# A change to a kernel

A Trainium2 kernel in raw Bass. Each change is traced through the code before it is run; then its result is given, and at the end why.

## The inputs

From the reference program:

~~~python
D_MODEL = 1024
BATCH = 1
SEQ = 256
DEPTH = 1
ATT_HEADS = 8
ATT_HEAD_DIM = 64
ATT_WIDTH = ATT_HEADS * ATT_HEAD_DIM
MOBA_BLOCK = 256
MOBA_TOPK = 3
MOBA_QBLOCK = 16
ROPE_THETA = 10000.0
HGRN_HEADS = 4
HGRN_KEY_DIM = 128
HGRN_VAL_DIM = 128
HGRN_FDIM = HGRN_HEADS * HGRN_KEY_DIM
HGRN_VDIM = HGRN_HEADS * HGRN_VAL_DIM
HGRN_CHUNK = 64
N_EXPERTS = 32
TOP_K = 4
D_EXPERT = 1024
SWIGLU_LIMIT = 7.0
SWIGLU_ALPHA = 1.702
MOE_BLOCK = 128
RMS_EPS = 1e-6
NEG = -1e30
IN_WIDTHS = [ATT_WIDTH, ATT_WIDTH, ATT_WIDTH,
             HGRN_FDIM, HGRN_FDIM, HGRN_VDIM, HGRN_VDIM,
             D_MODEL, D_MODEL]
D_IN = sum(IN_WIDTHS)
IN_SPLITS = list(np.cumsum(IN_WIDTHS)[:-1].tolist())
kernel_name = 'hybrid_moba_hgrn2_moe_block'
_drawn_inputs = setup_inputs
def setup_inputs(seed: int = 0) -> dict:
    key = jax.random.key(seed)
    ks = jax.random.split(key, 16)
    f32 = jnp.float32
    nrm = lambda k, shape, s: jax.random.normal(k, shape, f32) * s
    return {
        'x': jax.random.normal(ks[0], (BATCH, SEQ, D_MODEL), f32),
        'norm1_w': 1.0 + nrm(ks[1], (DEPTH, D_MODEL), 0.02),
        'w_in': nrm(ks[2], (DEPTH, D_MODEL, D_IN), D_MODEL ** -0.5),
        'moba_up': nrm(ks[3], (DEPTH, ATT_WIDTH, D_MODEL), ATT_WIDTH ** -0.5),
        'hgrn_lb_logits': nrm(ks[4], (DEPTH + 1, HGRN_FDIM), 0.1),
        'hgrn_norm_w': 1.0 + nrm(ks[5], (DEPTH, HGRN_VDIM), 0.02),
        'hgrn_up': nrm(ks[6], (DEPTH, HGRN_VDIM, D_MODEL), HGRN_VDIM ** -0.5),
        'w_out': nrm(ks[7], (DEPTH, D_MODEL, D_MODEL), D_MODEL ** -0.5),
        'norm2_w': 1.0 + nrm(ks[8], (DEPTH, D_MODEL), 0.02),
        'router_w': nrm(ks[9], (DEPTH, D_MODEL, N_EXPERTS), D_MODEL ** -0.5),
        'router_b': nrm(ks[10], (DEPTH, N_EXPERTS), 0.01),
        'w_gate_up': nrm(ks[11], (DEPTH, N_EXPERTS, D_MODEL, 2 * D_EXPERT), D_MODEL ** -0.5),
        'b_gate_up': nrm(ks[12], (DEPTH, N_EXPERTS, 2 * D_EXPERT), 0.01),
        'w_down': nrm(ks[13], (DEPTH, N_EXPERTS, D_EXPERT, D_MODEL), D_EXPERT ** -0.5),
        'b_down': nrm(ks[14], (DEPTH, N_EXPERTS, D_MODEL), 0.01),
        'final_norm_w': 1.0 + nrm(ks[15], (D_MODEL,), 0.02),
    }
def setup_inputs(seed=0):
    import zlib
    import numpy as np
    out = dict(_drawn_inputs(seed))
    spreads = {}
    factors = {'hgrn_lb_logits': 3.13,
     'hgrn_norm_w': 2.697,
     'b_gate_up': 8.0,
     'b_down': 8.0,
     'final_norm_w': 2.867}
    for name, (base, spread) in spreads.items():
        noise = np.random.default_rng([zlib.crc32(name.encode()), seed]).standard_normal(out[name].shape)
        drawn = base * np.exp(spread * noise) if base else spread * noise
        out[name] = __import__('jax').numpy.asarray(drawn.astype(out[name].dtype))
    for name, factor in factors.items():
        out[name] = (out[name] * factor).astype(out[name].dtype)
    return out
~~~

## The kernel

This version passes the check below. Parts that the changes do not touch are left out, as marked.

~~~python
import concourse.bass as bass
from concourse import mybir
from contextlib import ExitStack
F32 = mybir.dt.float32
F32R = mybir.dt.float32r
I32 = mybir.dt.int32
ALU = mybir.AluOpType
ACT = mybir.ActivationFunctionType
AX = mybir.AxisListType
P = 128
T = 256
TT = T // P
D = 1024
KD = D // P
HEADS, DH = 8, 64
GH, GK = 4, 128
CHUNK = 64
E = 32
TOPK = 4
CAP = 64
ROUNDS = T // CAP
DE = 1024
LIMIT, ALPHA = 7.0, 1.702
EPS = 1e-6
NEG = -1e30
BANKS = 8
SLOTS = 8
SCALE = DH ** -0.5
GROUP = 512
RING = 3
QA, KA, VA, QB, FB, IB, GB, GA0, GA1, GB0, GB1 = range(11)
LEVELS = [6, 5, 4, 3, 2, 1, 0]
NMASK = 7
DIAG = 6
LOADS = [FB, QB, QA, KA, VA, IB, GB, GA0, GA1, GB0, GB1, "mu", "hu", "wo0", "wo1"]
GATES = [("g0", GB, 0), ("g1", GB, 1)] + [(f"ga{j}", GA0 + j // 2, j % 2) for j in range(4)] + \
    [(f"gb{j}", GB0 + j // 2, j % 2) for j in range(4)]
PIECES = [(FB, 1, "dve", ("C", 0), None), (QB, 0, "dve", ("C", 1), None), (QB, 1, "dve", ("C", 0), "f1")] + \
    [(QA, j, "dve", ("A", j), None) for j in range(2)] + [(KA, j, "pool", ("B", j), None) for j in range(2)] + \
    [(VA, j, "dve", ("A", j), "qa1") for j in range(2)] + [(IB, j, "pool", ("B", j), "ka1") for j in range(2)] + \
    [(what, j, "dve", ("A", j), "va1" if n < 2 else GATES[n - 2][0]) for n, (_, what, j) in enumerate(GATES)] + \
    [("mu", j, "pool", ("Q", j), f"gb{2 + j // 2}") for j in range(4)] + \
    [("hu", j, "dve", ("Q", j), f"mu{j}") for j in range(4)] + \
    [("wo1", j, "dve", ("A", j), f"hu{2 * j + 1}") for j in range(2)]
AT_PIECE = {(p[0], p[1]): n for n, p in enumerate(PIECES)}
def lo_done(what, j):
    n = AT_PIECE[what, j]
    who = PIECES[n][2]
    return who, sum(1 for p in PIECES[:n + 1] if p[2] == who)
def bank_units():
    u = [("rows", "dve")] + [(f"xT{tt}{j}", "dve") for tt in range(TT) for j in range(2)]
    u += [("f0", "act"), ("f1", "act"), ("q0", "dve"), ("q1", "dve")]
    u += [("qa0", "act"), ("qa1", "act"), ("ka0", "act"), ("ka1", "act")]
    u += [("D", "dve"), ("X", "dve"), ("L6", "dve"), ("va0", "act"), ("L5", "dve"), ("L4", "dve"), ("va1", "act")]
    u += [("L3", "dve"), ("L2", "dve"), ("ib0", "act"), ("L1", "dve"), ("L0", "dve"), ("ib1", "act")]
    u += [("qT0", "act"), ("qT1", "act"), ("kT0", "act"), ("kT1", "act")]
    fill = ["g0", "g1", "ga0", "ga1", "ga2", "ga3", "gb0", "gb1", "gb2", "gb3"]
    for h in range(HEADS):
        u += [(f"sc{h}", "dve"), (fill[h], "act")] if h else [(fill[0], "act"), ("sc0", "dve")]
        if h >= 1:
            u += [(f"pT{h - 1}", "act")]
    u += [("o0", "act"), ("o1", "act"), (fill[8], "act"), ("pT7", "act"), ("ms0", "act"), ("ms1", "act")]
    u += [("ya0", "act"), ("ya1", "act"), (fill[9], "act")]
    u += [(f"mu{j}", "dve") for j in range(4)] + [(f"hu{j}", "dve") for j in range(4)]
    u += [(n, "dve") for n in ("wo00", "wo10", "wo01", "wo11", "h2T00", "h2T01", "rt0", "h2T10", "h2T11", "rt1", "rt", "pos", "all",
                              "wT")]
    return u
UNITS = bank_units()
AT_UNIT = {name: n for n, (name, _) in enumerate(UNITS)}
def drained(name):
    n = AT_UNIT[name]
    who = UNITS[n][1]
    return who, sum(1 for _, w in UNITS[:n + 1] if w == who)
class Steps:
    def __init__(self, eng, own):
        self.eng, self.own, self.count, self.last = eng, own, {}, None
    def did(self, ins, sem=None, by=1):
        sem = self.own if sem is None else sem
        key = sem.name
        self.count[key] = self.count.get(key, 0) + by
        ins.then_inc(sem, by)
        self.last = (sem, self.count[key])
    def settle(self):
        self.eng.wait_ge(*self.last)
def hybrid_block(nc, A, out):
    ctx = ExitStack()
    with ctx:
        def sb(name, shape, dt=F32):
            return ctx.enter_context(nc.sbuf_tensor(name, shape, dt))
        def sem(name):
            return ctx.enter_context(nc.semaphore(name))
        with ExitStack() as early:
            def over(name, pages, dt=F32R):
                return early.enter_context(nc.sbuf_tensor(name, [P, 1024 * pages], dt))[:]
# ... lines 95 to 108 left out
        with ExitStack() as later:
            later.enter_context(nc.sbuf_tensor("skip_m0", [P, 1024 * 9 + 768], F32))
            pick = later.enter_context(nc.sbuf_tensor("pick", [P, 256], F32R))[:].rearrange("p (f g s) -> p f g s", f=2, g=2)
            later.enter_context(nc.sbuf_tensor("skip_m8", [P, 1024], F32))
            bias_parts = later.enter_context(nc.sbuf_tensor("bias_parts", [P, 1024], F32R))[:]
        XN = sb("XN", [P, TT, D])
        M = sb("M", [P, 12 * 1024])
        S = sb("S", [P, SLOTS, 4096])
        X = sb("X", [P, TT, D])
        CST = sb("CST", [P, 1152])
        MSK = sb("MSK", [P, NMASK, CHUNK], I32)
        ROWS = sb("ROWS", [32, P])
        COLS = sb("COLS", [P, 32])
        SMALL = sb("SMALL", [P, 640])
# ... lines 123 to 129 left out
        SF = S[:].rearrange("p s n -> p (s n)")
        wr8 = [S[:, SLOTS - RING + s, :].rearrange("p (k n) -> p k n", k=KD) for s in range(RING)]
        wr4 = [S[:, SLOTS - RING + s, :].rearrange("p (k n) -> p k n", k=4) for s in range(RING)]
        def page(n, c=1):
            return SF[:, 1024 * n:1024 * (n + c)]
        qraw, kraw, rt1, rt2 = page(0), page(1), page(2), page(3)
        qs, kf, bcum, sgq = page(4), page(5), page(6), page(7)
        PT = page(4, 3).rearrange("p (h c) -> p h c", h=HEADS)
        DD = [page(8), page(9)]
        KQ = [page(10), page(11)]
        KX = page(12)
        logf = page(13)
        AT = page(14).rearrange("p (b h t) -> p b h t", b=2, h=GH)
        CT = page(15)[:, 0:512].rearrange("p (h t) -> p h t", h=GH)
        gT, oT, sq, rms = page(9), page(12), page(13), page(8)
        def mpage(n, c=1):
            return M[:, 1024 * n:1024 * (n + c)]
        QKT = mpage(0, 2).rearrange("p (a j t) -> p a j t", a=2, j=4)
        qT, kT = QKT[:, 0], QKT[:, 1]
        VI = mpage(2, 2).rearrange("p (a t n) -> p a t n", a=2, t=TT)
        va, ib = VI[:, 0], VI[:, 1]
        mixT = mpage(2, 2).rearrange("p (k t) -> p k t", k=KD)
        HT = mpage(4, 2).rearrange("p (k t) -> p k t", k=KD)
        HT1 = mpage(8, 2).rearrange("p (k t) -> p k t", k=KD)
        SM = mpage(6)[:, 0:768].rearrange("p (b c) -> p b c", b=2)
        reset = mpage(7)
        gaT, gbT = mpage(8, 2), mpage(10, 2)
        RW = mpage(6)[:, 0:KD * E].rearrange("p (k e) -> p k e", k=KD)
        RB = mpage(6)[:, 256:256 + E]
        lgT = mpage(6)[0:E, 512:512 + T]
        bias_raw = mpage(8)
        DN_B = mpage(8)[0:E, :]
        FW = mpage(11)
        hTe = mpage(0).rearrange("p (k s) -> p k s", k=KD)
        Y = mpage(1)
        gate, up = mpage(2)[:, 0:512], mpage(2)[:, 512:1024]
        sg, act = mpage(3)[:, 0:512], mpage(3)[:, 512:1024]
        actT = mpage(4)[:, 0:512].rearrange("p (c s) -> p c s", c=4)
        selT = mpage(4)[:, 512:768]
# ... lines 169 to 171 left out
        KEPT = sb("KEPT", [P, D])
        kept = [KEPT[:], mpage(10), mpage(5), mpage(6)]
        def h3(ap):
            return ap.rearrange("p (h t) -> p h t", h=GH)
# ... lines 176 to 186 left out
        CM = SMALL[:, 110:111]
# ... lines 188 to 196 left out
        CMI = sb("CMI", [1, 1], I32)
        def hi_part(where):
            buf, j = where
            if buf == "Q":
                return hi_a[:, 1024 * j:1024 * j + 1024].rearrange("p (k n) -> p k n", k=4)
            return {"A": hi_a, "B": hi_b, "C": hi_c}[buf][:, 2048 * j:2048 * j + 2048].rearrange("p (k n) -> p k n", k=KD)
        def raw_part(what, j, lo=False):
            s, kn = LOADS.index(what) % RING, 4 if what in ("mu", "hu") else KD
            whole = w_lo[s].rearrange("p (k n) -> p k n", k=kn) if lo else (wr4 if kn == 4 else wr8)[s]
            return whole[:, :, 256 * j:256 * j + 256]
        PS = [ctx.enter_context(nc.psum_tensor(f"PS{b}", [P, 512], F32)) for b in range(BANKS)]
# ... lines 208 to 210 left out
        def bank(name):
            return PS[AT_UNIT[name] % BANKS]
# ... lines 213 to 217 left out
        bank_filled = sem("bank_filled")
        drained_by = {"act": sem("drained_by_act"), "dve": sem("drained_by_dve")}
        act_step, dve_step, pool_step = sem("act_step"), sem("dve_step"), sem("pool_step")
        pool_ready = sem("pool_ready")
        eps_ready, root_ready, xn_ready = sem("eps_ready"), sem("root_ready"), sem("xn_ready")
        f_ready, logf_ready, sgq_ready = sem("f_ready"), sem("logf_ready"), sem("sgq_ready")
# ... lines 224 to 231 left out
        osq_ready, rms_ready, sig_ready, yb_ready, mix_ready = (
            sem(n) for n in ("osq_ready", "rms_ready", "sig_ready", "yb_ready", "mix_ready"))
        res_ready, root2_ready, xn2_ready = sem("res_ready"), sem("root2_ready"), sem("xn2_ready")
        lgmax_ready, lgexp_ready, mask_ready, wts_ready, rounds_ready = (
            sem(n) for n in ("lgmax_ready", "lgexp_ready", "mask_ready", "wts_ready", "rounds_ready"))
        ss3_ready, root3_ready, out_ready, out_stored = (
            sem(n) for n in ("ss3_ready", "root3_ready", "out_ready", "out_stored"))
        ident_loaded = sem("ident_loaded")
        hi_ready, lo_ready = sem("hi_ready"), {"dve": sem("lo_ready_dve"), "pool": sem("lo_ready_pool")}
        hT_hi_ready, hT_lo_ready = sem("hT_hi_ready"), sem("hT_lo_ready")
        mix_hi_ready, mix_lo_ready = sem("mix_hi_ready"), sem("mix_lo_ready")
        ya_lo_ready, o_ready, o_hi_ready = sem("ya_lo_ready"), sem("o_ready"), sem("o_hi_ready")
        first_loaded, cst_loaded, router_loaded = sem("first_loaded"), sem("cst_loaded"), sem("router_loaded")
        slot_loaded = [sem(f"slot_loaded{s}") for s in range(SLOTS)]
        kept_loaded, last_loaded = sem("kept_loaded"), sem("last_loaded")
        weights_used = sem("weights_used")
        selw_ready = sem("selw_ready")
        sel_ready, selT_filled, selT_drained = sem("sel_ready"), sem("selT_filled"), sem("selT_drained")
        gath_filled, hTe_ready = sem("gath_filled"), sem("hTe_ready")
        gu_filled, gu_drained = sem("gu_filled"), sem("gu_drained")
        gate_ready, sigm_ready, act_ready = sem("gate_ready"), sem("sigm_ready"), sem("act_ready")
        up_ready = sem("up_ready")
        actT_filled, actT_ready = sem("actT_filled"), sem("actT_ready")
        y_filled, y_ready, moe_done = sem("y_filled"), sem("y_ready"), sem("moe_done")
        def filled(eng, name):
            eng.wait_ge(bank_filled, AT_UNIT[name] + 1)
        def wait_drained(eng, name):
            who, n = drained(name)
            eng.wait_ge(drained_by[who], n)
# ... lines 261 to 265 left out
        for g in range(11):
            load_src[g] = wi[:, :, g * GROUP:(g + 1) * GROUP]
        last_unit = {FB: "f1", QB: "q1", QA: "qa1", KA: "ka1", VA: "va1", IB: "ib1", GB: "g1", GA0: "ga1",
                     GA1: "ga3", GB0: "gb1", GB1: "gb3", "mu": "mu3", "hu": "hu3", "wo0": "wo10", "wo1": "wo11"}
        wgu = A["w_gate_up"].rearrange("l e (s p k) n -> (l e) s p (k n)", p=P, k=2)
# ... lines 271 to 273 left out
        def form_lo(eng, tensor_tensor, what, j):
            n = AT_PIECE[what, j]
            eng.wait_ge(hi_ready, n + 1)
            tensor_tensor(raw_part(what, j, lo=True), raw_part(what, j), hi_part(PIECES[n][3]),
                          ALU.subtract).then_inc(lo_ready[PIECES[n][2]], 1)
        block = ctx.enter_context(nc.Block())
        @block.sync
        def _(sp):
# ... lines 282 to 284 left out
            def load(e, m, slot=None):
                e, s, slot = e + m // 6, m % 6, (m - 1) % SLOTS if slot is None else slot
                src = wgu[e, s] if s < 4 else wdn[e, s - 4]
                if len(src.shape) == 3:
                    src = src[0]
                sp.dma_start(S[:, slot, :], src).then_inc(slot_loaded[slot], 16)
            def keep(k):
                sp.dma_start(kept[k], wgu[1, 2, :, 1024 * k:1024 * k + 1024]).then_inc(kept_loaded, 16)
            for n, what in enumerate(LOADS):
# ... lines 294 to 309 left out
                if n == 1:
                    sp.dma_start(CST[:, 128:], A["cst"][:, 128:]).then_inc(cst_loaded, 16)
                    sp.dma_start(MSK[:], A["lmask"].rearrange("p (m t) -> p m t", t=CHUNK)).then_inc(lmask_loaded, 16)
            filled(sp, "hu3")
            for m in (2, 3, 5):
# ... lines 315 to 323 left out
            def used(q, m):
                i, s = q * 4 + m // 6, m % 6
                if s == 5:
                    sp.wait_ge(y_filled, i + 1)
                elif s == 3:
                    sp.wait_ge(gu_filled, i * 2 + 2)
                else:
                    sp.wait_ge(weights_used, i * 4 + min(s, 3) + 1)
            def load_four(q, e, stop=24):
                for m in range(stop):
                    used(q, m - SLOTS)
                    load(e, m)
# ... lines 336 to 354 left out
        def _(pool):
            st = Steps(pool, pool_step)
            st.did(nc.gpsimd.memset(reset, 1.0))
            st.settle()
            nc.gpsimd.memset(reset.rearrange("p (c t) -> p c t", t=CHUNK)[:, :, 0:1], 0.0).then_inc(pool_ready, 1)
            nc.gpsimd.memset(page(14), 0.0).then_inc(pool_ready, 1)
            pool.wait_ge(cst_loaded, 16)
            for raw, units, done in ((qraw, "qa", q_roped), (kraw, "ka", k_roped)):
# ... lines 363 to 383 left out
        def _(se):
# ... lines 385 to 387 left out
            with nc.allow_non_contiguous_dma(reason="8-byte pieces, once"):
                se.dma_start(n2w.rearrange("p (s k) -> p s k", k=2),
                             A["norm2_w"].rearrange("l (s p k) -> p (l s) k", p=P, k=2)).then_inc(n2w_loaded, 16)
            def root(dst, src, scale):
                return nc.scalar.activation(dst, src, ACT.Sqrt, bias=eps, scale=scale)
            se.wait_ge(eps_ready, 1)
# ... lines 394 to 400 left out
            st.did(nc.scalar.activation(lbd, lbd, ACT.Exp), lb_ready)
            def copy_out(name, dst, src=None):
                filled(se, name)
                st.did(nc.scalar.copy(dst, bank(name)[:] if src is None else src), drained_by["act"])
            def round_hi(what, j):
                n = AT_PIECE[what, j]
                if PIECES[n][4]:
                    filled(se, PIECES[n][4])
                m = LOADS.index(what)
                se.wait_ge(w_loaded[m % RING], 16 * (m // RING + 1))
                st.did(nc.scalar.copy(hi_part(PIECES[n][3]), raw_part(what, j)), hi_ready)
# ... lines 412 to 430 left out
            def decays(n):
                lv = LEVELS[n]
                h = 1 << lv
                d4 = DD[n % 2].rearrange("p (b f t) -> p b f t", f=2, t=h)
                se.wait_ge(diff_ready, n + 1)
                nc.scalar.activation(d4[:, :, 0, :], d4[:, :, 0, :], ACT.Exp, scale=-1.0)
                st.did(nc.scalar.activation(d4[:, :, 1, :], d4[:, :, 1, :], ACT.Exp), decay_ready)
            se.wait_ge(dec_in_ready, 1)
            bl = h3(bcum)[:, :, CHUNK - 1:T:CHUNK]
            st.did(nc.scalar.activation(dec.rearrange("p (c h) -> p h c", c=2), bl[:, :, 1:3], ACT.Exp), dec_ready)
            decays(0)
            se.wait_ge(dx_ready, 1)
            dx = h3(KX)[:, :, CHUNK:3 * CHUNK]
            st.did(nc.scalar.activation(dx, dx, ACT.Exp), dx_exp)
            decays(1)
            copy_out("qa0", qraw[:, 0:512])
            copy_out("qa1", qraw[:, 512:1024])
            for j in range(2):
                round_hi(VA, j)
            copy_out("ka0", kraw[:, 0:512])
            copy_out("ka1", kraw[:, 512:1024])
            decays(2)
            for j in range(2):
                round_hi(IB, j)
            copy_out("va0", va[:, 0, :])
            decays(3)
            decays(4)
            copy_out("va1", va[:, 1, :])
            decays(5)
            decays(6)
            for j in range(2):
                round_hi(GB, j)
            copy_out("ib0", ib[:, 0, :])
            copy_out("ib1", ib[:, 1, :])
            for name, dst in (("qT0", qT), ("qT1", qT), ("kT0", kT), ("kT1", kT)):
                j = int(name[2])
                copy_out(name, dst[:, 2 * j:2 * j + 2, :].rearrange("p a t -> p (a t)"))
            gates = [("g0", gT, 0), ("g1", gT, 1)] + [(f"ga{j}", gaT, j) for j in range(4)] + \
                [(f"gb{j}", gbT, j) for j in range(4)]
            def gate_out(n):
                name, dst, j = gates[n]
                copy_out(name, dst[:, 512 * j:512 * j + 512])
            def exps(h):
                se.wait_ge(smax_ready, h + 1)
                s = SM[:, h % 2, :]
                nc.scalar.activation(s[:, 0:128], s[:, 0:128], ACT.Exp, bias=nmx[:, 2 * h:2 * h + 1], scale=SCALE,
                                     accum_out=rsum[:, 2 * h:2 * h + 1])
                st.did(nc.scalar.activation(s[:, 128:384], s[:, 128:384], ACT.Exp, bias=nmx[:, 2 * h + 1:2 * h + 2],
                                            scale=SCALE, accum_out=rsum[:, 2 * h + 1:2 * h + 2]), exp_ready)
# ... lines 480 to 494 left out
            for dst, src in ((RW.rearrange("p (s k) e -> p s (k e)", k=2),
                              A["router_w"].rearrange("l (s p k) e -> p (l s) (k e)", p=P, k=2)),
                             (RB, A["router_b"].to_broadcast([P, E]))):
                se.dma_start(dst, src).then_inc(router_loaded, 16)
            for j in range(2):
                filled(se, f"ms{j}")
# ... lines 501 to 529 left out
            for x in range(4):
                se.dma_start(bias_raw[E * x:E * x + E, :], b_gu[x % 2]).then_inc(bias_loaded, 16)
            se.dma_start(FW, A["final_norm_w"].unsqueeze(0).to_broadcast([P, D])).then_inc(moe_small_loaded, 16)
            for n in range(2):
                for tt in range(TT):
# ... lines 535 to 554 left out
            def expert(i, b):
                for half in range(2):
                    se.wait_ge(gate_ready, 2 * i + half + 1)
                    c = slice(256 * half, 256 * half + 256)
                    nc.scalar.activation(sg[:, c], gate[:, c], ACT.Sigmoid, scale=ALPHA).then_inc(sigm_ready, 1)
            def drain_y(i, b):
                se.wait_ge(y_filled, i + 1)
                rows = slice(64 * b, 64 * b + 64)
                nc.scalar.copy(Y[rows, 0:512], multi[0:64, :])
                nc.scalar.copy(Y[rows, 512:1024], multi[64:128, :]).then_inc(y_ready, 1)
            def pair(p):
                expert(p * 2, 0)
                drain_y(p * 2, 0)
                expert(p * 2 + 1, 1)
                se.wait_ge(selT_filled, p + 1)
                nc.scalar.copy(selT, multi[:, 0:T]).then_inc(selT_drained, 1)
                drain_y(p * 2 + 1, 1)
# ... lines 572 to 603 left out
        def _(ve):
            st = Steps(ve, dve_step)
            v = nc.vector
            def drain(name, ins):
                st.did(ins, drained_by["dve"])
            st.did(v.memset(eps, EPS), eps_ready)
# ... lines 610 to 620 left out
            def weighted_T(name, tt, j, w, dst):
                filled(ve, name)
                drain(name, v.tensor_tensor(dst[:, 4 * j:4 * j + 4, P * tt:P * tt + P],
                                            bank(name)[:].rearrange("p (k t) -> p k t", k=4),
                                            w[:, 4 * j:4 * j + 4].unsqueeze(2).to_broadcast([P, 4, P]), ALU.mult))
# ... lines 626 to 633 left out
            def lo(what, j):
                form_lo(ve, v.tensor_tensor, what, j)
# ... lines 636 to 655 left out
            for j in range(2):
                ve.wait_ge(sgq_ready, j + 1)
                c = slice(512 * j, 512 * j + 512)
                drain(f"q{j}", v.tensor_tensor(qs[:, c], bank(f"q{j}")[:], sgq[:, c], ALU.mult))
            ve.wait_ge(drained_by["dve"], st.count[drained_by["dve"].name])
            st.did(v.tensor_scalar(SMALL[:, 608:609], eps, 1.0, None, ALU.mult), qk_ready)
            ve.wait_ge(logf_ready, 1)
            ve.wait_ge(pool_ready, 1)
            st.did(v.tensor_tensor_scan(bcum[:], reset, logf[:], 0.0, ALU.mult, ALU.add), dec_in_ready)
            st.settle()
            def differences(n):
                lv = LEVELS[n]
                h = 1 << lv
                if n >= 2:
                    ve.wait_ge(kq_ready, n - 1)
                if lv == 6:
                    d4 = DD[n % 2].rearrange("p (b f t) -> p b f t", f=2, t=h)
                    b4 = bcum.rearrange("p (b f t) -> p b f t", f=2, t=h)
                    v.tensor_tensor(d4[:, :, 0, :], b4[:, :, 0, :], b4[:, :, 0, h - 1:h].to_broadcast([P, 8, h]),
                                    ALU.subtract)
                    st.did(v.tensor_copy(d4[:, :, 1, :], b4[:, :, 1, :]), diff_ready)
                else:
                    n_b = 1024 // (2 * h)
                    d3 = DD[n % 2].rearrange("p (b t) -> p b t", t=2 * h)
                    b3 = bcum.rearrange("p (b t) -> p b t", t=2 * h)
                    st.did(v.tensor_tensor(d3, b3, b3[:, :, h - 1:h].to_broadcast([P, n_b, 2 * h]), ALU.subtract),
                           diff_ready)
            def factors(n):
                lv = LEVELS[n]
                h = 1 << lv
                ve.wait_ge(decay_ready, n + 1)
                if n >= 2:
                    filled(ve, f"L{LEVELS[n - 2]}")
                kq4, d4, k4, q4 = (a.rearrange("p (b f t) -> p b f t", f=2, t=h)
                                   for a in (KQ[n % 2], DD[n % 2], kf, qs))
                v.tensor_tensor(kq4[:, :, 0, :], k4[:, :, 0, :], d4[:, :, 0, :], ALU.mult)
                st.did(v.tensor_tensor(kq4[:, :, 1, :], q4[:, :, 1, :], d4[:, :, 1, :], ALU.mult), kq_ready)
            def cross_factors():
                kx, kq, b3, k3, q3 = (h3(a) for a in (KX, KQ[0], bcum, kf, qs))
                dx = h3(KX)
                C = CHUNK
                st.settle()
                v.tensor_tensor(dx[:, :, C:2 * C], b3[:, :, 2 * C - 1:2 * C].to_broadcast([P, GH, C]), b3[:, :, C:2 * C],
                                ALU.subtract)
                st.did(v.tensor_copy(dx[:, :, 2 * C:3 * C], b3[:, :, 2 * C:3 * C]), dx_ready)
                ve.wait_ge(dx_exp, 1)
                v.tensor_tensor(kx[:, :, C:2 * C], k3[:, :, C:2 * C], dx[:, :, C:2 * C], ALU.mult)
                v.tensor_tensor(kx[:, :, 2 * C:3 * C], q3[:, :, 2 * C:3 * C], dx[:, :, 2 * C:3 * C], ALU.mult)
                ve.wait_ge(dec_ready, 1)
                v.tensor_tensor(kx[:, :, 0:C], kq[:, :, 0:C], dec[:, 0:4].unsqueeze(2).to_broadcast([P, GH, C]), ALU.mult)
                st.did(v.tensor_tensor(kx[:, :, 3 * C:4 * C], kq[:, :, 3 * C:4 * C],
                                       dec[:, 4:8].unsqueeze(2).to_broadcast([P, GH, C]), ALU.mult), kx_ready)
            halves = AT.rearrange("p b h t -> p (b h) t")
            def take_level(name, m):
                filled(ve, name)
                for o in (0, CHUNK):
                    r = slice(o, o + CHUNK)
                    ins = v.copy_predicated(halves[r, :, r], MSK[r, m, :].unsqueeze(1).to_broadcast([CHUNK, 8, CHUNK]),
                                            bank(name)[r, :].rearrange("p (b t) -> p b t", t=CHUNK))
                drain(name, ins)
                st.settle()
            def take_level6():
                filled(ve, "L6")
                for b in range(2):
                    src = bank("L6")[CHUNK * b:CHUNK * b + CHUNK, 0:GH * CHUNK].rearrange("p (h t) -> p h t", h=GH)
                    ins = v.tensor_copy(AT[0:CHUNK, b, :, CHUNK:P], src)
                drain("L6", ins)
                st.settle()
            differences(0)
            differences(1)
            factors(0)
            cross_factors()
            ve.wait_ge(lmask_loaded, 16)
            ve.wait_ge(pool_ready, 2)
            factors(1)
            for j in range(2):
                lo(VA, j)
            take_level("D", DIAG)
            filled(ve, "X")
            drain("X", v.tensor_copy(CT.rearrange("p h t -> p (h t)"), bank("X")[:]))
            for n in range(len(LEVELS)):
                if n + 2 < len(LEVELS):
                    differences(n + 2)
                if LEVELS[n] == 6:
                    take_level6()
                else:
                    take_level(f"L{LEVELS[n]}", LEVELS[n])
                if n + 2 < len(LEVELS):
                    factors(n + 2)
            def softmax_max(h):
                filled(ve, f"sc{h}")
                if h >= 2:
                    filled(ve, f"pT{h - 2}")
                s = SM[:, h % 2, :]
                drain(f"sc{h}", v.tensor_tensor(s, bank(f"sc{h}")[:, 0:384], amask, ALU.add))
                st.settle()
                st.did(v.reduce_max(mx[:, 0:1], s[:, 0:128], AX.X))
                st.did(v.reduce_max(mx[:, 1:2], s[:, 128:384], AX.X))
                st.settle()
                st.did(v.tensor_scalar(nmx[:, 2 * h:2 * h + 2], mx, -SCALE, None, ALU.mult), smax_ready)
            def softmax_norm(h):
                ve.wait_ge(exp_ready, h + 1)
                s = SM[:, h % 2, :]
                st.did(v.reciprocal(rinv[:, 2 * h:2 * h + 2], rsum[:, 2 * h:2 * h + 2]))
                st.settle()
                v.tensor_scalar(s[:, 0:128], s[:, 0:128], rinv[:, 2 * h:2 * h + 1], None, ALU.mult)
                st.did(v.tensor_scalar(s[:, 128:384], s[:, 128:384], rinv[:, 2 * h + 1:2 * h + 2], None, ALU.mult),
                       prob_ready)
# ... lines 764 to 809 left out
            def residual(tt, n):
                name = f"wo{tt}{n}"
                filled(ve, name)
                xs = X[:, tt, 512 * n:512 * n + 512]
                drain(name, v.tensor_tensor(xs, bank(name)[:], xs, ALU.add))
                st.settle()
                st.did(v.tensor_copy(SMALL[:, 610:611], eps), res_ready)
            def normalise(tt):
                ve.wait_ge(root2_ready, tt + 1)
                st.did(v.reciprocal(rstd[:, tt:tt + 1], rroot[:, tt:tt + 1]))
                st.settle()
                for n in range(2):
                    c = slice(512 * n, 512 * n + 512)
                    st.did(v.tensor_scalar(XN[:, tt, c].rearrange("p (s k q) -> p s k q", s=2, k=2),
                                           X[:, tt, c].rearrange("p (s q k) -> p s k q", s=2, k=2),
                                           rstd[:, tt:tt + 1], None, ALU.mult), xn2_ready)
            def drain_logits(tt):
                filled(ve, f"rt{tt}")
                drain(f"rt{tt}", v.tensor_copy(lgT[:, P * tt:P * tt + P], bank(f"rt{tt}")[0:E, 0:P]))
# ... lines 829 to 886 left out
            def select(e):
                slots = iota[:, 0:CAP].unsqueeze(1).unsqueeze(1).to_broadcast([P, TT, 2, CAP])
                taken = posm[:, :, bass.ds(e, 2)].unsqueeze(3).to_broadcast([P, TT, 2, CAP])
                v.tensor_tensor(sel.rearrange("p t (f s) -> p t f s", f=2), slots, taken,
                                ALU.is_equal).then_inc(sel_ready, 1)
            def select_weighted(e):
                for tt in range(TT):
                    for f in range(2):
                        ins = v.tensor_scalar(selw[:, tt, CAP * f:CAP * f + CAP], iota[:, 0:CAP],
                                              posm[:, tt, bass.ds(e + f, 1)], wts[:, tt, bass.ds(e + f, 1)],
                                              ALU.is_equal, ALU.mult)
                ins.then_inc(selw_ready, 1)
            def bias_selector(e):
                rows = rowtab[:, :, bass.ds(e, 2)].unsqueeze(3).to_broadcast([P, 2, 2, CAP])
                v.tensor_copy(pick.rearrange("p f g s -> p g f s"), rows)
            def drain_gathered(p):
                for part, src in enumerate((gath, multi if isinstance(p, int) and p == 0 else gu[0])):
                    ve.wait_ge(gath_filled, p * 2 + part + 1)
                    v.tensor_tensor(hTe[:, 4 * part:4 * part + 4, :], src[:].rearrange("p (k s) -> p k s", k=4),
                                    n2w[:, 4 * part:4 * part + 4].unsqueeze(2).to_broadcast([P, 4, P]),
                                    ALU.mult).then_inc(hTe_ready, 1)
# ... lines 908 to 921 left out
            def drain_actT(i):
                ve.wait_ge(actT_filled, i + 1)
                v.tensor_copy(actT, multi[:].rearrange("p (c s) -> p c s", c=4)).then_inc(actT_ready, 1)
            def pair(p, e, last=False):
                activate(p * 2, 0)
                select_weighted(e)
# ... lines 928 to 980 left out
        def _(pe):
            mm, tr = nc.tensor.matmul, nc.tensor.transpose
            n_unit = [0]
            def begin(name):
                assert UNITS[n_unit[0]][0] == name, (name, UNITS[n_unit[0]])
                if n_unit[0] >= BANKS:
                    wait_drained(pe, UNITS[n_unit[0] - BANKS][0])
                return bank(name)
            def end(ins):
                ins.then_inc(bank_filled, 1)
                n_unit[0] += 1
            def weights(what, name):
                n = LOADS.index(what)
                if name == "f0":
                    pe.wait_ge(first_loaded, 16)
                else:
                    pe.wait_ge(w_loaded[n % RING], 16 * (n // RING + 1))
                return wr4[n % RING] if what in ("mu", "hu") else wr8[n % RING]
            def proj_T(name, what, j, src, kn=KD):
                ps, w = begin(name), weights(what, name)
                for a in range(2):
                    for k in range(kn):
                        c = P * (2 * j + a)
                        ins = mm(ps[:, T * a:T * a + T], w[:, k, c:c + P], src[:, k, :], start=(k == 0), stop=(k == kn - 1))
                end(ins)
            def proj(name, what, tt, src):
                ps, w = begin(name), weights(what, name)
                for k in range(KD):
                    if name == "wo00" and k % 2 == 0:
                        pe.wait_ge(mix_step, k // 2 + 1)
                    ins = mm(ps[:], src[:, k, P * tt:P * tt + P], w[:, k, :], start=(k == 0), stop=(k == KD - 1))
                end(ins)
            def transposed(name, tt, j):
                ps = begin(name)
                for a in range(4):
                    k = 4 * j + a
                    ins = tr(ps[:, P * a:P * a + P], XN[:, tt, P * k:P * k + P], ident)
                end(ins)
# ... lines 1019 to 1027 left out
            def wait_lo(what, j):
                who, n = lo_done(what, j)
                pe.wait_ge(lo_ready[who], n)
            def split_T(name, what, j, hi=hT_hi, lo=hT_lo, lo_there=(hT_lo_ready, 1), kn=KD):
                ps = begin(name)
                n = AT_PIECE[what, j]
                w_h, w_l = hi_part(PIECES[n][3]), raw_part(what, j, lo=True)
                pe.wait_ge(hi_ready, n + 1)
                for a in range(2):
                    for w, x in ((w_h, hi), (w_l, hi), (w_h, lo)):
                        if a == 0 and w is w_l:
                            wait_lo(what, j)
                        if a == 0 and x is lo:
                            pe.wait_ge(*lo_there)
                        for k in range(kn):
                            ins = mm(ps[:, T * a:T * a + T], w[:, k, P * a:P * a + P], x[:, k, :],
                                     start=(k == 0 and w is w_h and x is hi), stop=(k == kn - 1 and x is lo))
                end(ins)
# ... lines 1046 to 1069 left out
            def level(name):
                if name == "D":
                    pe.wait_ge(qk_ready, 1)
                    lhs, rhs = h3(kf), h3(qs)
                elif name == "X":
                    pe.wait_ge(kx_ready, 1)
                    lhs = rhs = h3(KX)
                else:
                    n = LEVELS.index(int(name[1]))
                    pe.wait_ge(kq_ready, n + 1)
                    lhs = rhs = h3(KQ[n % 2])
                ps = begin(name)
                C = CHUNK
                for h in range(GH):
                    if name == "X":
                        ins = mm(ps[:, P * h:P * h + P], lhs[:, h, 0:P], rhs[:, h, P:T], start=True, stop=True)
                    elif name == "L6":
                        for b in range(2):
                            ins = mm(ps[C * b:C * b + C, C * h:C * h + C], lhs[:, h, P * b:P * b + C],
                                     rhs[:, h, P * b + C:P * b + P], start=True, stop=True)
                    else:
                        for b in range(2):
                            for o in (0, C):
                                c = slice(P * b + o, P * b + o + C)
                                ins = mm(ps[o:o + C, C * (GH * b + h):C * (GH * b + h) + C], lhs[:, h, c], rhs[:, h, c],
                                         start=True, stop=True)
                end(ins)
            for name in ("D", "X", "L6"):
                level(name)
            split("va0", VA, 0)
            level("L5")
            level("L4")
            split("va1", VA, 1)
            level("L3")
            level("L2")
# ... lines 1105 to 1117 left out
            def probs_T(h):
                ps = begin(f"pT{h}")
                pe.wait_ge(prob_ready, h + 1)
                for a in range(3):
                    ins = tr(ps[:, P * a:P * a + P], SM[:, h % 2, P * a:P * a + P], ident)
                end(ins)
            split_T(*GATES[0])
            wait_drained(pe, "kT1")
            for h in range(HEADS):
                ps = begin(f"sc{h}")
                r = slice(64 * (h % 2), 64 * (h % 2) + 64)
                for c, q, k in ((0, 0, 0), (128, 1, 1), (256, 1, 0)):
                    ins = mm(ps[:, c:c + P], qT[r, h // 2, P * q:P * q + P], kT[r, h // 2, P * k:P * k + P],
                             start=True, stop=True)
                end(ins)
                if h >= 1:
                    split_T(*GATES[h])
                if h >= 1:
                    probs_T(h - 1)
            wait_drained(pe, "ib1")
            wait_drained(pe, "L0")
            wait_drained(pe, "X")
            for j in range(2):
                ps = begin(f"o{j}")
                for a in range(2):
                    h = 2 * j + a
                    c = slice(P * h, P * h + P)
                    mm(ps[:, T * a:T * a + P], ib[:, 0, c], AT[:, 0, h, :], start=True, stop=True)
                    mm(ps[:, T * a + P:T * a + T], ib[:, 1, c], AT[:, 1, h, :], start=True, stop=False)
                    ins = mm(ps[:, T * a + P:T * a + T], ib[:, 0, c], CT[:, h, :], start=False, stop=True)
                end(ins)
            split_T(*GATES[8])
            probs_T(7)
            for j in range(2):
                ps = begin(f"ms{j}")
                pe.wait_ge(osq_ready, j + 1)
                end(mm(ps[:], ones, sq[:, 512 * j:512 * j + 512], start=True, stop=True))
            wait_drained(pe, "pT7")
            for j in range(2):
                ps = begin(f"ya{j}")
                for a in range(2):
                    for q, k, c in ((0, 0, 0), (1, 1, 128), (1, 0, 256)):
                        for f in range(2):
                            h = 4 * j + 2 * a + f
                            ins = mm(ps[64 * f:64 * f + 64, T * a + P * q:T * a + P * q + P],
                                     va[:, k, 64 * h:64 * h + 64], PT[:, h, c:c + P], start=(c < 256), stop=(c != 128))
                end(ins)
# ... lines 1165 to 1179 left out
            def keep_clock(n, free_bank):
                for _ in range(n):
                    mm(free_bank[:], ident, CST[:, 0:512], start=True, stop=True)
            def logits_T(tt):
                ps = begin(f"rt{tt}")
                pe.wait_ge(router_loaded, 32)
                for k in range(KD):
                    if k % 4 == 0:
                        wait_drained(pe, f"h2T{tt}{k // 4}")
                    ins = mm(ps[0:E, 0:P], RW[:, k, :], HT[:, k, P * tt:P * tt + P], start=(k == 0), stop=(k == KD - 1))
                end(ins)
# ... lines 1191 to 1216 left out
            def gather(p):
                pe.wait_ge(sel_ready, p + 1)
                for part, dst in enumerate((gath, multi if isinstance(p, int) and p == 0 else gu[0])):
                    for a in range(4):
                        k = 4 * part + a
                        for tt in range(TT):
                            ins = mm(dst[:, P * a:P * a + P], XN[:, tt, P * k:P * k + P], sel[:, tt, :],
                                     start=(tt == 0), stop=(tt == TT - 1))
                    ins.then_inc(gath_filled, 1)
            def combine():
                for tt in range(TT):
                    for n in range(2):
                        mm(acc[tt][n][:], selT[:, P * tt:P * tt + P], Y[:, 512 * n:512 * n + 512],
                           start=False, stop=True, skip_group_check=True)
            def arrived(q, m, opening):
                if opening and m == SLOTS:
                    pe.wait_ge(kept_loaded, 64)
                    return None
                slot, before = (m, 0) if opening and m < SLOTS else ((m - 1) % SLOTS, q * 3 + (m - 1) // SLOTS)
                pe.wait_ge(slot_loaded[slot], before * 16 + 16)
                return slot
            def gate_up(q, i, m, b, opening, final=False):
                tok = slice(CAP * b, CAP * b + CAP)
                def one(half, k, slot, kk):
                    for g in range(2):
                        c = 1024 * g + 512 * half
                        w = kept[2 * kk + g][:, c - 1024 * g:c - 1024 * g + 512] if slot is None else \
                            gu_slot[slot][:, kk, c:c + 512]
                        ins = mm(gu[half][64 * g:64 * g + 64, :], hTe[:, k, tok], w, start=(k == 0), stop=(k == KD - 1))
                    return ins
                for s in range(4):
# ... lines 1248 to 1264 left out
                    else:
                        for half in range(2):
                            for kk in range(2):
                                ins = one(half, 6 + kk, slot, kk)
                            ins.then_inc(gu_filled, 1)
            def down(q, i, m, opening, final=False):
                pe.wait_ge(act_ready, i * 2 + 2)
                pe.wait_ge(y_ready, i + 1)
# ... lines 1273 to 1276 left out
                for kh in range(2):
                    slot = arrived(q, m + kh, opening)
                    for k in range(4):
                        if final and kh == 1 and k == 2:
                            pe.wait_ge(last_loaded, 16)
                        for n in range(2):
                            ins = mm(multi[64 * n:64 * n + 64, :], actT[:, k, 64 * kh:64 * kh + 64],
                                     dn_slot[slot][:, k, 512 * n:512 * n + 512], start=(kh == 0 and k == 0),
                                     stop=(kh == 1 and k == 3))
                    ins.then_inc(y_filled if kh else weights_used, 1)
            def four(q, first=None):
                for h in range(2):
                    p, i, m = q * 2 + h, q * 4 + 2 * h, 12 * h
                    opening = first == "biases"
                    pe.wait_ge(hTe_ready, 1 if opening and h == 0 else p * 2 + 2)
                    gate_up(q, i, m, 0, opening)
                    if h == 1 or first != "biases":
# ... lines 1294 to 1341 left out
_INS = ['x', 'norm1_w', 'w_in', 'moba_up', 'hgrn_lb_logits', 'hgrn_norm_w', 'hgrn_up', 'w_out', 'norm2_w', 'router_w',
# ... lines 1343 to 1367 left out
def kernel(**inputs):
# ... lines 1369 to 1375 left out
    for name, a in [(n, _np.ascontiguousarray(inputs[n])) for n in _INS] + [("cst", cst), ("lmask", lmask)]:
        arrays[f"in_{name}_dram"] = a
        args[name] = nc.dram_tensor(f"in_{name}_dram", a.shape, _mybir.dt.from_np(a.dtype), kind="ExternalInput").ap()
    out = nc.dram_tensor("out_0_dram", (1, T, D), F32, kind="ExternalOutput").ap()
# ... lines 1380 to 1383 left out
~~~

## The check

Each version is built for the chip and then run in the instruction-level simulator with its race detector on. The run must end, and the outputs must be finite and agree with the reference within bounds. A version can fail by a data race, a semaphore race, a deadlock, NaN or inf, wrong values, a read of memory that it has not written, or a refusal by the build. The simulator fills memory that was never written with NaN and refuses most reads of bytes that still belong to an earlier tile.

## Change 1, to the kernel above

~~~diff
--- before.py
+++ after.py
@@ -51,7 +51,7 @@
     u = [("rows", "dve")] + [(f"xT{tt}{j}", "dve") for tt in range(TT) for j in range(2)]
     u += [("f0", "act"), ("f1", "act"), ("q0", "dve"), ("q1", "dve")]
     u += [("qa0", "act"), ("qa1", "act"), ("ka0", "act"), ("ka1", "act")]
-    u += [("D", "dve"), ("X", "dve"), ("L6", "dve"), ("va0", "act"), ("L5", "dve"), ("L4", "dve"), ("va1", "act")]
+    u += [("D", "dve"), ("X", "act"), ("L6", "act"), ("va0", "act"), ("L5", "dve"), ("L4", "dve"), ("va1", "act")]
     u += [("L3", "dve"), ("L2", "dve"), ("ib0", "act"), ("L1", "dve"), ("L0", "dve"), ("ib1", "act")]
     u += [("qT0", "act"), ("qT1", "act"), ("kT0", "act"), ("kT1", "act")]
     fill = ["g0", "g1", "ga0", "ga1", "ga2", "ga3", "gb0", "gb1", "gb2", "gb3"]
@@ -139,7 +139,7 @@
         KQ = [page(10), page(11)]
         KX = page(12)
         logf = page(13)
-        AT = page(14).rearrange("p (b h t) -> p b h t", b=2, h=GH)
+        AT = page(14).rearrange("p (g f t) -> p g f t", g=2 * GH, f=2)
         CT = page(15)[:, 0:512].rearrange("p (h t) -> p h t", h=GH)
         gT, oT, sq, rms = page(9), page(12), page(13), page(8)
         def mpage(n, c=1):
@@ -449,6 +449,9 @@
                 round_hi(VA, j)
             copy_out("ka0", kraw[:, 0:512])
             copy_out("ka1", kraw[:, 512:1024])
+            se.wait_ge(pool_ready, 2)
+            copy_out("X", CT.rearrange("p h t -> p (h t)"))
+            copy_out("L6", AT[0:CHUNK, :, 1, :], bank("L6")[0:CHUNK, :].rearrange("p (g t) -> p g t", t=CHUNK))
             decays(2)
             for j in range(2):
                 round_hi(IB, j)
@@ -705,21 +708,10 @@
                 v.tensor_tensor(kx[:, :, 0:C], kq[:, :, 0:C], dec[:, 0:4].unsqueeze(2).to_broadcast([P, GH, C]), ALU.mult)
                 st.did(v.tensor_tensor(kx[:, :, 3 * C:4 * C], kq[:, :, 3 * C:4 * C],
                                        dec[:, 4:8].unsqueeze(2).to_broadcast([P, GH, C]), ALU.mult), kx_ready)
-            halves = AT.rearrange("p b h t -> p (b h) t")
             def take_level(name, m):
                 filled(ve, name)
-                for o in (0, CHUNK):
-                    r = slice(o, o + CHUNK)
-                    ins = v.copy_predicated(halves[r, :, r], MSK[r, m, :].unsqueeze(1).to_broadcast([CHUNK, 8, CHUNK]),
-                                            bank(name)[r, :].rearrange("p (b t) -> p b t", t=CHUNK))
-                drain(name, ins)
-                st.settle()
-            def take_level6():
-                filled(ve, "L6")
-                for b in range(2):
-                    src = bank("L6")[CHUNK * b:CHUNK * b + CHUNK, 0:GH * CHUNK].rearrange("p (h t) -> p h t", h=GH)
-                    ins = v.tensor_copy(AT[0:CHUNK, b, :, CHUNK:P], src)
-                drain("L6", ins)
+                drain(name, v.copy_predicated(AT[:, :, 0, :], MSK[:, m, :].unsqueeze(1).to_broadcast([P, 8, CHUNK]),
+                                              bank(name)[:].rearrange("p (g t) -> p g t", t=CHUNK)))
                 st.settle()
             differences(0)
             differences(1)
@@ -731,14 +723,10 @@
             for j in range(2):
                 lo(VA, j)
             take_level("D", DIAG)
-            filled(ve, "X")
-            drain("X", v.tensor_copy(CT.rearrange("p h t -> p (h t)"), bank("X")[:]))
             for n in range(len(LEVELS)):
                 if n + 2 < len(LEVELS):
                     differences(n + 2)
-                if LEVELS[n] == 6:
-                    take_level6()
-                else:
+                if LEVELS[n] != 6:
                     take_level(f"L{LEVELS[n]}", LEVELS[n])
                 if n + 2 < len(LEVELS):
                     factors(n + 2)
@@ -1085,7 +1073,8 @@
                         ins = mm(ps[:, P * h:P * h + P], lhs[:, h, 0:P], rhs[:, h, P:T], start=True, stop=True)
                     elif name == "L6":
                         for b in range(2):
-                            ins = mm(ps[C * b:C * b + C, C * h:C * h + C], lhs[:, h, P * b:P * b + C],
+                            c = C * (GH * b + h)
+                            ins = mm(ps[0:C, c:c + C], lhs[:, h, P * b:P * b + C],
                                      rhs[:, h, P * b + C:P * b + P], start=True, stop=True)
                     else:
                         for b in range(2):
@@ -1142,8 +1131,12 @@
                 for a in range(2):
                     h = 2 * j + a
                     c = slice(P * h, P * h + P)
-                    mm(ps[:, T * a:T * a + P], ib[:, 0, c], AT[:, 0, h, :], start=True, stop=True)
-                    mm(ps[:, T * a + P:T * a + T], ib[:, 1, c], AT[:, 1, h, :], start=True, stop=False)
+                    for b in range(2):
+                        o = T * a + P * b
+                        mm(ps[:, o:o + P], ib[0:CHUNK, b, c], AT[0:CHUNK, GH * b + h].rearrange("p f t -> p (f t)"),
+                           start=True, stop=False)
+                        mm(ps[:, o + CHUNK:o + P], ib[CHUNK:P, b, c],
+                           AT[CHUNK:P, GH * b + h, 0, :], start=False, stop=(b == 0))
                     ins = mm(ps[:, T * a + P:T * a + T], ib[:, 0, c], CT[:, h, :], start=False, stop=True)
                 end(ins)
             split_T(*GATES[8])
~~~

### Trace

1. The diff, hunk by hunk.
 - `bank_units`: X and L6 change owner from "dve" to "act". `drained` counts shift for every later unit.
 - `AT`: the same page(14), viewed as `p (g f t)`, g=8, f=2, t=64.
 - ScalarE queue: `pool_ready` wait of 2, then X to CT and L6 to `AT[0:64, :, 1, :]`, between the ka1 copy and `decays(2)`.
 - VectorE `take_level`: one 128-row `copy_predicated` into `AT[:, :, 0, :]`; `take_level6` and the X drain go.
 - `level("L6")`: both b outputs go to partitions 0:64, eight column blocks of 64.
 - The o0/o1 matmuls: each K=128 product over `AT` is split into two K=64 products on partitions 0:64 and 64:128.

2. Do the drain counts match the issue orders? `UNITS` has rows 0, xT 1–4, f0 5, f1 6, q0 7, q1 8, qa0 9, qa1 10, ka0 11, ka1 12, D 13, X 14, L6 15, va0 16, L5 17, L4 18, va1 19, L3 20, L2 21, ib0 22, L1 23, L0 24, ib1 25. ACT units in order are f0, f1, qa0, qa1, ka0, ka1, X (7th), L6 (8th), va0, va1, ib0, ib1. The ACT code issues `copy_out("ka1"...)`, then X, L6, then va0, va1, so the 7th and 8th increments are X and L6. VectorE drains D and then L5, L4, L3, in list order. The counts agree.

3. Deadlock? ACT now blocks on `filled` X and L6 before `decays(2)`.
 - PE reaches X after ka1 and D. X needs `kx_ready`, which VectorE gives after `dx_exp` and `dec_ready`; ACT issued both before the qa copies.
 - `begin("X")` waits for unit 6, f1. `begin("L6")` waits for unit 7, q0, drained by VectorE long before. L6 also needs `kq_ready` 1 from `factors(0)`, issued before `cross_factors`.
 - D needs `qk_ready`, also earlier.
 - VectorE before the D drain runs `factors(1)` (needs `decays(1)`, earlier on ACT) and `lo(VA, j)` (needs `round_hi(VA, j)`, issued before the ka copies).
 - Later, VectorE `factors(2)` waits `decay_ready` 3 and `filled` L6. ACT has passed X and L6 by then and needs only `diff_ready` 3, from `differences(2)`, which precedes `factors(2)`.
 - Bank reuse: ib0 (22) waits X, L1 (23) waits L6, L0 (24) waits va0. ACT does X and L6 without needing any of these.
 No cycle appears.

4. Removed VectorE blocks took waits with them: `filled` X, `filled` L6 and a settle. Does something lose its order? `factors(2)` overwrites KQ[0], which L6 reads; it keeps `filled(ve, f"L{LEVELS[n - 2]}")`, L6 for n=2. `differences(2)` overwrites DD[0], read by `factors(0)`; `ve.wait_ge(kq_ready, n - 1)` is 1. `differences(3)` waits 2, after `factors(1)`. For KX, X is read by PE only; a later writer of page(12), oT, is in unseen lines, but o0 follows X on PE in order. Closed by the waits inside those two helpers.

5. Are page(14) bytes written and ordered for ACT? Pool memsets the whole page as the second `pool_ready` increment, and ACT executes `se.wait_ge(pool_ready, 2)` before writing. VectorE has its own `pool_ready` 2 wait before `factors(1)`. ACT writes f=1, free offsets 64..127 of each 128-block, rows 0:64; VectorE writes f=0, offsets 0..63. The bytes are disjoint, though interleaved on the same partitions, so no order is needed. CT is written whole, [128, 512] from a full X bank, after `filled`. Whether an older owner of page(15) exists is in left-out lines; the printed ones show none.

6. Shapes and operands. L6 source `bank("L6")[0:64, :]` as [64, 8, 64], destination [64, 8, 64]; PE fills columns 64*(4b+h), so b=0, h=0 gives 0, b=1, h=0 gives 256 and b=1, h=3 gives 448..511. All 512 columns of rows 0:64 are written before being read. ACT reading fp32 PSUM into SBUF is legal. `copy_predicated` has one PSUM tensor input, the mask in SBUF broadcast to [128, 8, 64], all starting at partition 0. D and L5..L0 write rows o:o+64 for both o, every block, so all 128 rows are filled.

7. Do the values land right? Old AT held row r of half 0 in columns 0:64 and of half 1 in columns 64:128. Now rows 64:128 put their diagonal block in f=0. The new matmul reads `AT[CHUNK:P, GH * b + h, 0, :]` into `ps[:, o + CHUNK:o + P]`, the second half's query columns. Rows 0:64 read f=0 then f=1 as 128 contiguous columns: the diagonal, then the L6 cross block. The old lower-left block was zero, so dropping it is exact. The g index is 4b+h on both sides.

8. Accumulation. j=0, a=0, b=0: o=0, start over columns 0:128, then add into 64:128. b=1: o=128, start over 128:256, add into 192:256, then CT with `start=False` over 128:256. The start at o=128 clears the bank's has_written bits, not its data; columns 0:128 have had their last addition, so they are safe. Before each add, the preceding start has set the bits of exactly those columns. a=1 repeats at 256 and 384. Columns 0:64 get start but no later product with stop; the PSUM page of the Trainium skill says the stop flag has no observable effect on hardware. The closing product in the same bank has `stop=True`. Whether the group check objects to a stop over half the started columns no printed line tells.

9. Row tiles. The two K=64 products use partitions 0:64 and 64:128, hence different row groups, and write one bank and overlapping columns. The PSUM page of the Trainium skill warns that different row tiles may not access one bank at once, with software responsible, and that this raises a collision. No semaphore separates the two. The tensor-engine page says MATMULs start and complete in program order, but also that different row groups overlap, so completion order does not remove this. On silicon this is a real hazard. For the check, the question is whether the race detector models collisions between two writes on one PE queue; the code does not show that. The score matmuls already use rows 64:128 as operands, so the operand position itself is legal, but heads on rows 0:64 and heads on rows 64:128 have different banks there, which gives no precedent.

10. Are all AT and CT writers waited for before o0? `wait_drained(pe, "ib1")` waits the ACT count through ib1, the 12th or so act unit, past X and L6; `wait_drained(pe, "L0")` covers D and L5..L0; X is asked for again. ACT is in order, so these cover every byte. For `ib`, both halves come from ib0 and ib1, covered by the same wait.

11. Weighing. Counts, order, bytes and values all close. The riskiest new access is the second K=64 product into the first one's bank; for data, PE order and the set bits close it, while the row-tile collision stays open as a possible data race. The half-covered stop is a smaller doubt. The forecast is a pass, with the bank conflict as the likeliest failure.

Verdict before the run: it passes the check (chance of passing: 69 in 100).

### Result

The version failed with a data race.

~~~text
PsumBankConflict: PSUM bank conflict (core 0): PE WRITE(PS5) and the earlier PE WRITE(PS5) both use PSUM bank 5, partitions 0-31, and nothing orders them: the earlier instruction is PE instruction #939 and engine PE is only synchronized with PE instructions through #833. PSUM collision: two Tensor Engine matmuls from different row tiles (stationary operands at SBUF partitions 0 and 64, tiling mode 64x128) write the same PSUM bank quadrant (partitions 0-127 and 0-127) without ordering. The PE array runs different row tiles of one tiling mode concurrently; on trn2 this is NRT error 1004 (PSUM_COLLISION) at 4 or more fp32 columns per matmul and silently wrong sums at 1-2 columns.
Prior Instruction I-3107 :  PE Matmult wait:S[drained_by_act]>=26 out=[dt.float32@PS5_set:[[512, 128], [1, 128]]] in=[dt.float32@S_set+14336:[[32768, 64], [1, 128]], dt.float32@M_set+3072:[[12288, 64], [1, 128]]] start_tensor_calc=True stop_tensor_calc=False tile_size=(64, 128) tile_position=(0, 0) 
Current Instruction I-3108 :  PE Matmult out=[dt.float32@PS5_set+64:[[512, 128], [1, 64]]] in=[dt.float32@S_set+2111488:[[32768, 64], [1, 64]], dt.float32@M_set+789504:[[12288, 64], [1, 128]]] start_tensor_calc=False stop_tensor_calc=True tile_size=(64, 128) tile_position=(64, 0) 
~~~

## Trying a fix

Step 9 found this fault: in bank 5, unit `o0`, I-3107 uses `ib[0:CHUNK, b, c]` and I-3108 uses `ib[CHUNK:P, b, c]`. A repair must order both directions, because the next `b` returns to row tile 0. Waits on PE's own completions keep the new layout.

~~~diff
--- before.py
+++ after.py
@@ -254,4 +254,5 @@
         actT_filled, actT_ready = sem("actT_filled"), sem("actT_ready")
         y_filled, y_ready, moe_done = sem("y_filled"), sem("y_ready"), sem("moe_done")
+        row_tile_step = sem("row_tile_step")
         def filled(eng, name):
             eng.wait_ge(bank_filled, AT_UNIT[name] + 1)
@@ -1127,4 +1128,5 @@
             wait_drained(pe, "L0")
             wait_drained(pe, "X")
+            row_tiles = Steps(pe, row_tile_step)
             for j in range(2):
                 ps = begin(f"o{j}")
@@ -1134,8 +1136,11 @@
                     for b in range(2):
                         o = T * a + P * b
-                        mm(ps[:, o:o + P], ib[0:CHUNK, b, c], AT[0:CHUNK, GH * b + h].rearrange("p f t -> p (f t)"),
-                           start=True, stop=False)
-                        mm(ps[:, o + CHUNK:o + P], ib[CHUNK:P, b, c],
-                           AT[CHUNK:P, GH * b + h, 0, :], start=False, stop=(b == 0))
+                        row_tiles.did(mm(ps[:, o:o + P], ib[0:CHUNK, b, c],
+                                         AT[0:CHUNK, GH * b + h].rearrange("p f t -> p (f t)"),
+                                         start=True, stop=False))
+                        row_tiles.settle()
+                        row_tiles.did(mm(ps[:, o + CHUNK:o + P], ib[CHUNK:P, b, c],
+                                         AT[CHUNK:P, GH * b + h, 0, :], start=False, stop=(b == 0)))
+                        row_tiles.settle()
                     ins = mm(ps[:, T * a + P:T * a + T], ib[:, 0, c], CT[:, h, :], start=False, stop=True)
                 end(ins)
~~~

Each K=64 product completes before the next one starts, in both directions, so two row tiles never write the bank together. The 16 increments come from PE alone and each wait follows its own increment, so no deadlock or semaphore race arises. One more semaphore is taken. Remaining risks are the group check on columns 0:64, which never see a stop, and the K=128 product over `CT` beside K=64 products. Both look smaller than the cured fault. Chance of passing: 82 in 100.

The patched version passed the check.

The run confirms the row-tile cause. It also shows that the check accepts columns 0:64, and likewise 256:320 for `a` of 1, without a stop, and a `CT` product followed by a K=64 product with no wait between them. The patched version was not run on a chip. The patch cures the fault and gives up overlap of lower and upper products. "must order both directions" holds for row tiles that alternate in one bank, as they do here. No other printed place needs mending.

## Why change 1 failed

The rule that decides the case is on the Trainium skill's PSUM page: different row tiles of one tiling mode may not write one bank quadrant at once, and software must order them. Before the change, the products over `ib[:, 0, c]` and `ib[:, 1, c]` were K=128, so there was no second row tile to collide with.

A chip would be harmed: the page reports error 1004 measured for such writes at four or more fp32 columns, and here there are 64 or more. This kernel on a chip: not run.

The trace in hindsight. Step 9 reached the cause, and the forecast then gave it too little weight. The step left open "whether the race detector models collisions between two writes on one PE queue". The check lists a data race among the failures, and the PSUM page states the rule for two TensorE writes, which share one queue. That was enough to forecast a failure by a data race.

Step 11 is false where it says "for data, PE order and the set bits close it". Step 9 had already said that completion order does not remove the overlap, and the page reports error 1004 or silently wrong sums.

Step 8's doubt about the stop over half the started columns is settled for this check: the patched version keeps `stop=(b == 0)` and passes. The recounts in steps 2, 3, 6 and 10 hold.

To carry over. When a change makes TensorE products from different row tiles of one tiling mode write the same PSUM bank quadrant, as K=64 products at partitions 0 and 64 do here, look for a semaphore wait between the row tiles; program order on TensorE is not enough.
